# A change to a kernel

A Trainium2 kernel in Tile. Each change is traced through the code before it is run; then its result is given, and at the end why.

## The inputs

From the reference program:

~~~python
D_MODEL = 1024
BATCH = 1
SEQ = 256
DEPTH = 2
N_BRANCH = 4
W_BRANCH = 256
NORM_EPS = 1e-6
S5_GROUP = 16
S5_GROUPS = W_BRANCH // S5_GROUP
S5_STATE = 64
ATT_HEADS = 4
ATT_DIM = W_BRANCH // ATT_HEADS
IDX_HEADS = 4
IDX_DIM = 32
TOPK_MAX = 256
Q_BLOCK = 128
ROPE_THETA = 10000.0
RG_BLOCKS = 4
RG_BDIM = W_BRANCH // RG_BLOCKS
RG_C = 8.0
CONV_WIDTH = 4
RW_HEADS = 4
RW_DIM = W_BRANCH // RW_HEADS
RW_DECAY_LORA = 32
RW_A_LORA = 32
RW_GATE_LORA = 64
RW_GN_EPS = 64e-5
RW_WIDTHS = (W_BRANCH, W_BRANCH, W_BRANCH, RW_DECAY_LORA, RW_A_LORA, RW_GATE_LORA)
RW_COLS = 3 * W_BRANCH + RW_DECAY_LORA + RW_A_LORA + RW_GATE_LORA
IN_WIDTHS = (W_BRANCH,
             W_BRANCH, W_BRANCH, W_BRANCH,
             IDX_HEADS * IDX_DIM, IDX_DIM, IDX_HEADS,
             W_BRANCH, W_BRANCH,
             RW_COLS)
D_IN = 6 * W_BRANCH + IDX_HEADS * IDX_DIM + IDX_DIM + IDX_HEADS + RW_COLS
N_EXPERTS = 16
N_GROUPS = 4
EXP_PER_GROUP = N_EXPERTS // N_GROUPS
TOP_K = 2
~~~

The reference program's inputs, by name, type and shape:

~~~text
x: float32 [1, 256, 1024]
c: float32 [1, 1024]
positions: int32 [1, 256]
ada_w: float32 [2, 1024, 6144]
ada_b: float32 [2, 6144]
mix_norm_g: float32 [2, 1024]
w_in: float32 [2, 1024, 2596]
gate_w: float32 [2, 1024, 4096]
gate_b: float32 [2, 4096]
branch_w: float32 [2, 4, 256, 1024]
out_w: float32 [2, 1024, 1024]
s5_lam_re: float32 [2, 16, 64]
s5_lam_im: float32 [2, 16, 64]
s5_log_step: float32 [2, 16]
s5_b_re: float32 [2, 16, 64, 16]
s5_b_im: float32 [2, 16, 64, 16]
s5_c_re: float32 [2, 16, 16, 64]
s5_c_im: float32 [2, 16, 16, 64]
s5_d: float32 [2, 256]
s5_glu_w: float32 [2, 256, 256]
s5_glu_b: float32 [2, 256]
rg_conv_w: float32 [2, 4, 256]
rg_conv_b: float32 [2, 256]
rg_wr: float32 [2, 4, 64, 64]
rg_br: float32 [2, 4, 64]
rg_wi: float32 [2, 4, 64, 64]
rg_bi: float32 [2, 4, 64]
rg_lam: float32 [2, 256]
rw_mu: float32 [2, 896]
rw_w0: float32 [2, 256]
rw_w_up: float32 [2, 32, 256]
rw_a0: float32 [2, 256]
rw_a_up: float32 [2, 32, 256]
rw_g_up: float32 [2, 64, 256]
rw_k_k: float32 [2, 256]
rw_k_a: float32 [2, 256]
rw_r_k: float32 [2, 4, 64]
rw_gn_w: float32 [2, 256]
rw_gn_b: float32 [2, 256]
ffn_norm_g: float32 [2, 1024]
router_w: float32 [1024, 16]
router_b: float32 [16]
exp_w1: float32 [2, 16, 1024, 512]
exp_w3: float32 [2, 16, 1024, 512]
exp_w2: float32 [2, 16, 512, 1024]
final_norm_g: float32 [1024]
~~~

## The kernel

This version passes the check below. Parts that the changes do not touch are left out, as marked.

~~~python
import math
from contextlib import ExitStack
import numpy as np
import concourse.bass as bass
import concourse.tile as tile
from concourse import mybir
from concourse.bass import ds
F32 = mybir.dt.float32
BF16 = mybir.dt.bfloat16
I32 = mybir.dt.int32
F32R = mybir.dt.float32r
AF = mybir.ActivationFunctionType
OP = mybir.AluOpType
AX = mybir.AxisListType
ET = mybir.EngineType
P = 128
L, D, T = 2, 1024, 256
W = 256
KT = D // P
NE, NPAIR, DE = 16, 8, 512
# ... lines 21 to 27 stand in the diff
PSB = dict(acc=3, mx=2, rw=3)
TM = (164, 256, 256, 256)
ROUND = 12582912.0
BIG, TINY = 1.0e30, 2.0 ** -126
MASKED = -3.0e38
TAKEN = -3.4e38
COLS = [("mix_g", 8), ("ffn_g", 8), ("gate_b", 32), ("lam_re", 8), ("lam_im", 8), ("log_step", 8),
# ... lines 35 to 50 left out
def emit(tc, I, out):
    with ExitStack() as ctx:
        _emit(ctx, tc, I, out)
def flat(ap):
    n = len(ap.shape)
    if n == 2:
        return ap
    names = " ".join("abcd"[: n - 1])
    return ap.rearrange(f"p {names} -> p ({names})")
def bc(ap, shape):
    return ap.to_broadcast(list(shape))
class Pages:
    def __init__(self, pool, name, n):
        self.tiles = [pool.tile([P, 2048], F32, tag=f"{name}{i}", name=f"{name}{i}") for i in range(n)]
        self.free_pages = list(range(n))
        self.slots = []
        self.used = {}
        self.owner = {}
    def page(self):
        i = self.free_pages.pop(0)
        return i
    def take(self, shape, dt=F32):
        n = 1
        for d in shape[1:]:
            n *= d
        k = (n + 511) // 512
        if k > 2:
            i = self.page()
            raw, own = self.tiles[i][:, 0:n], (i, None)
        else:
            got = None
            if k == 1:
                if not self.slots:
                    i = self.page()
                    self.used[i] = 0
                    self.slots += [(i, j) for j in range(4)]
                got = self.slots.pop(0)
            else:
                for q in self.slots:
                    if q[1] % 2 == 0 and (q[0], q[1] + 1) in self.slots:
                        got = q
                        self.slots.remove(q)
                        self.slots.remove((q[0], q[1] + 1))
                        break
                if got is None:
                    i = self.page()
                    self.used[i] = 0
                    self.slots += [(i, j) for j in range(2, 4)]
                    got = (i, 0)
            i, j = got
            self.used[i] += k
            raw, own = self.tiles[i][:, 512 * j:512 * j + n], (i, (j, k))
        if dt != F32:
            raw = raw.bitcast(dt)
            assert raw.shape[1] == n
        ap = raw
        if len(shape) > 2:
            names = "abcde"[: len(shape) - 1]
            ap = raw.rearrange(f"p ({' '.join(names)}) -> p {' '.join(names)}", **dict(zip(names, shape[1:])))
        self.owner[id(ap)] = (ap, own)
        return ap
    def free(self, *aps):
        for ap in aps:
            _, (i, s) = self.owner.pop(id(ap))
            if s is None:
# ... lines 116 to 119 left out
            self.used[i] -= k
            if not self.used[i]:
                self.slots = [q for q in self.slots if q[0] != i]
                self.free_pages.append(i)
def _emit(ctx, tc, I, out):
    nc = tc.nc
    V, S, G, PE = nc.vector, nc.scalar, nc.gpsimd, nc.tensor
    const = ctx.enter_context(tc.tile_pool(name="const", bufs=1))
    small = ctx.enter_context(tc.tile_pool(name="small", bufs=2))
    psp = ctx.enter_context(tc.tile_pool(name="psp", bufs=1, space=bass.MemoryType.PSUM))
    hH, hL = (const.tile([P, 2048], F32R, tag=n, name=n) for n in ("h_hi", "h_lo"))
    R = Pages(const, "ring", NR)
    M = Pages(const, "page", NM)
    uid = [0]
    def ct(name, shape, dt=F32):
        return const.tile(list(shape), dt, tag=name, name=name)
    def sm(tag, shape, dt=F32, bufs=2):
        uid[0] += 1
        return small.tile(list(shape), dt, tag=tag, name=f"{tag}_{uid[0]}", bufs=bufs)
    def wt(tag):
        uid[0] += 1
        return small.tile([P, 1024], F32R, tag=tag, name=f"{tag}_{uid[0]}", bufs=NW)
    def pt(tag, shape):
# ... lines 143 to 149 stand in the diff
        plan, k, ng, seen = [], 0, len(groups), [0] * 4
        for c in PLAN:
            if c.isdigit():
                plan += adas[k:k + ng] + [("gate", l, seen[int(c)], int(c))]
                k += ng
                seen[int(c)] += 1
            else:
                plan.append(("br", l, "abcd".index(c)))
        return plan
    for kt in range(KT):
        order.append((("ada", 0, 0, kt), I["ada_w"][0, 0, kt], 2048))
        if kt == XAT:
            order.append((("x",), I["x"].rearrange("(a p) d -> p a d", p=P), None))
    for l in range(L):
# ... lines 164 to 167 left out
        for b, n in enumerate(TM):
            order.append((("tm", l, b), I["w_tm"][l, b], KT * n))
        for b in range(3):
            order.append((("fm", l, b), I["w_fm"][l, b], 2048))
        for key in fill_plan(l):
            order.append((key, I[{"br": "branch"}.get(key[0], key[0]) + "_w"][key[1:]], 2048))
        for k2 in range(4):
            order.append((("out", l, k2), I["out_w"][l, k2], 2048))
        for pr in range(NPAIR + 1):
            if pr < NPAIR:
                order.extend((("w13", l, pr, kt), I["w13"][l, pr, kt], 2048) for kt in range(KT))
            if pr:
                order.extend((("w2", l, pr - 1, ft), I["w2"][l, pr - 1, ft], 2048) for ft in range(4))
    def issue():
        key, src, n = order[state["next"]]
        if n is None:
            state["next"] += 1
            t = M.take(list(src.shape))
            nc.sync.dma_start(t, src)
            loaded[key] = (t, M)
            return True
        pages = R if R.free_pages else M if state["wide"] and len(M.free_pages) > state["keep"] else None
        if pages is None:
            return False
        state["next"] += 1
        t = pages.take([P, 2048])
        nc.sync.dma_start(t[:, :n], src[:, :n])
        loaded[key] = (t, pages)
        return True
# ... lines 197 to 203 stand in the diff
    def get(key):
        if key not in loaded:
            ahead()
        return loaded[key][0]
    def done(*keys):
        for key in keys:
            t, pages = loaded.pop(key)
            pages.free(t)
        ahead()
# ... lines 213 to 218 stand in the diff
    for l in range(L):
        c = ct(f"cols{l}", [P, NCOL])
        nc.scalar.dma_start(c, I["cols"][l])
        cols.append(c)
    def col(l, name, i=0, n=1):
        o = COL[name][0] + i
        return cols[l][:, o:o + n]
    pos_i = ct("pos_i", [P, 2], I32)
    nc.scalar.dma_start(pos_i, I["pos"])
    freq = ct("freq", [P, 48])
    nc.scalar.dma_start(freq, row("freq", 48))
    rtb = ct("rtb", [P, NE])
    nc.scalar.dma_start(rtb, row("router_b", NE))
    rtw = ct("rtw", [P, KT, NE])
    nc.scalar.dma_start(rtw, I["router_w"])
    rel = M.take([P, P])
    G.iota(rel, pattern=[[1, P]], base=0, channel_multiplier=-1, allow_small_or_imprecise_dtypes=True)
    identr = ct("identr", [P, P], F32R)
    V.tensor_scalar(identr, rel, 0.0, None, op0=OP.is_equal)
    ident = identr.bitcast(F32)
    before = ct("before", [P, P], BF16)
    V.tensor_scalar(before, rel, 0.0, None, op0=OP.is_gt)
    M.free(rel)
    ones_b = ct("ones_b", [P, P], BF16)
    V.memset(ones_b, 1.0)
    blk1 = ct("blk1", [P, P])
# ... lines 245 to 247 left out
    slots, t = ct("slots", [P, 2 * P], BF16), M.take([P, 2 * P])
    G.iota(t, pattern=[[1, 2 * P]], base=0, channel_multiplier=0, allow_small_or_imprecise_dtypes=True)
# ... lines 250 to 252 left out
    G.iota(ti, pattern=[[1, 64]], base=0, channel_multiplier=0)
    for j in range(2):
        G.iota(si[64 * j:64 * j + 64], pattern=[[0, 64]], base=0, channel_multiplier=1)
    m2 = ct("m2", [P, 2, 64])
    V.tensor_tensor(m2[:, 0], ti, si, OP.is_gt)
    V.tensor_tensor(m2[:, 1], ti, si, OP.is_ge)
    eye = ct("eye", [P, 64])
    V.tensor_tensor(eye, ti, si, OP.is_equal)
    V.tensor_tensor(si, ti, si, OP.bitwise_xor)
    lev = ct("lev", [P, 6, 64], BF16)
    for k in range(6):
        V.tensor_scalar(ti, si, k, None, op0=OP.logical_shift_right)
        V.scalar_tensor_tensor(lev[:, k], ti, 1.0, m2[:, 0], op0=OP.is_equal, op1=OP.mult)
    M.free(si, ti)
    code16 = ct("code16", [P, NE])
    G.iota(code16, pattern=[[-1, NE]], base=NE, channel_multiplier=0, allow_small_or_imprecise_dtypes=True)
    ebase = ct("ebase", [P, NE])
    for e0, b_ in ((0, 32), (8, 96)):
        G.iota(ebase[:, e0:e0 + 8], pattern=[[P, 8]], base=b_, channel_multiplier=0, allow_small_or_imprecise_dtypes=True)
    tie = ct("tie", [P, 4, 4])
# ... lines 273 to 276 left out
    cw_c = ct("cw_c", [P, 1])
# ... lines 278 to 281 left out
        V.tensor_scalar(i, a.bitcast(I32), 1, None, op0=OP.logical_shift_right)
# ... lines 283 to 290 left out
    def rsqrt1(o, a, tag):
        i, t, h = sm(tag + "i", [P, 1], I32), sm(tag + "t", [P, 1]), sm(tag + "h", [P, 1])
        V.tensor_scalar(i, a.bitcast(I32), 1, None, op0=OP.logical_shift_right)
        V.tensor_scalar(h, a, -0.5, None, op0=OP.mult)
        V.tensor_scalar(i, i, -1.0, float(0x5F3759DF), op0=OP.mult, op1=OP.add)
        y = i.bitcast(F32)
        for k in range(3):
            V.tensor_scalar(t, y, y, h, op0=OP.mult, op1=OP.mult)
            nx = o if k == 2 else sm(tag + f"y{k}", [P, 1])
            V.scalar_tensor_tensor(nx, t, 1.5, y, op0=OP.add, op1=OP.mult)
            y = nx
    def mean_square(t, s0, s1, u):
        V.tensor_scalar(u, s0, 1.0 / D, 1e-6, op0=OP.mult, op1=OP.add)
        V.scalar_tensor_tensor(t, s1, 1.0 / D, u, op0=OP.mult, op1=OP.add)
# ... lines 305 to 332 left out
        V.tensor_scalar(q, q, 1.0, None, op0=OP.add)
# ... lines 334 to 369 left out
        V.tensor_scalar(p, p, 1.0, None, op0=OP.add)
        V.tensor_scalar(n, n, 127.0, 8388608.0, op0=OP.add, op1=OP.mult)
# ... lines 372 to 374 left out
    def log1p_twice(o, q, t, s):
        V.tensor_scalar(o, q, 2.0, None, op0=OP.add)
        V.reciprocal(o, o)
        V.tensor_tensor(o, o, q, OP.mult)
        V.tensor_tensor(t, o, o, OP.mult)
        V.tensor_scalar(s, t, 4.0 / 17, 4.0 / 15, op0=OP.mult, op1=OP.add)
        for c in (13, 11, 9, 7, 5, 3):
            V.tensor_tensor(s, s, t, OP.mult)
            V.tensor_scalar(s, s, 4.0 / c, None, op0=OP.add)
# ... lines 384 to 395 stand in the diff
    G.memset(ones_f, 1.0)
    def ada(l, g, kt):
        early = (l, g) in EARLY
        if kt == 0:
            b = M.take([P, 512])
            G.memset(b, 0.0)
            nc.scalar.dma_start(b[0:P:32, :], I["ada_b"][l, g])
            part[l, g] = b, pt("acc", [P, 512]) if early else M.take([P, 2048])
        b, p = part[l, g]
        w = get(("ada", l, g, kt))
        if early:
            for j in range(4):
                PE.matmul(p[32 * j:32 * j + 32, :], csil[:, kt, :], w[:, 512 * j:512 * j + 512],
                          start=kt == 0, stop=kt == KT - 1)
        else:
            for j in range(4):
                js = slice(512 * j, 512 * j + 512)
                if kt == 0:
                    S.activation(p[:, js], w[:, js], AF.Copy, scale=csil[:, kt, 0:1])
                else:
                    V.scalar_tensor_tensor(p[:, js], w[:, js], csil[:, kt, 0:1], p[:, js], op0=OP.mult, op1=OP.add)
        done(("ada", l, g, kt))
        if kt == KT - 1:
            if not early:
                a, p = p, pt("acc", [P, 512])
# ... lines 421 to 432 left out
    def ada_rows(o, r, j0):
        for j in range(2):
            p = pt("mx", [P, 512])
            q = slice(32 * (j0 + j), 32 * (j0 + j) + 1)
            PE.matmul(p, ones_f[q, :], r[q, :], start=True, stop=True)
            S.activation(o[:, 512 * j:512 * j + 512], p, AF.Copy, scale=0.5)
    def mod_values(l, g, r):
        o = ada_cols(r)
        if g < 2:
            sh = sm(f"shift{g}", [P, KT])
            V.tensor_copy(sh, flat(o[:, 2 * g:2 * g + 2, :]))
            mod[l, "shift", g] = sh
        if g != 1:
            sc = sm(f"scale{g}", [P, KT])
            j = 2 if g == 0 else 0
            V.scalar_tensor_tensor(sc, flat(o[:, j:j + 2, :]), 1.0, col(l, "mix_g" if g == 0 else "ffn_g", 0, 8),
                                   op0=OP.add, op1=OP.mult)
            mod[l, "scale", g // 2] = sc
# ... lines 451 to 454 left out
        if g == 2:
            rs, t = sm("rtws", [P, KT, NE], F32, 1), M.take([P, KT, NE])
            V.tensor_tensor(rs, rtw, bc(mod[l, "scale", 1][:, :, None], [P, KT, NE]), OP.mult)
            V.tensor_tensor(t, rtw, bc(mod[l, "shift", 1][:, :, None], [P, KT, NE]), OP.mult)
            p = pt("mx", [P, NE])
            for kt in range(KT):
                PE.matmul(p, ones_f, t[:, kt], start=kt == 0, stop=kt == KT - 1)
# ... lines 462 to 464 left out
            mod[l, "router"] = rs, rb
    def gate_rows(l, i):
        r = mod[l, "rows", i]
        o = M.take([P, 2, 512])
        ada_rows(flat(o), r, 2 * i)
        M.free(r)
        return flat(o), o
    def squares(ss, x, a, f):
        q = M.take([P, 512])
# ... lines 474 to 482 stand in the diff
    def norms(x):
        ss = square_sums()
        for a in range(2):
            for f in range(2):
                squares(ss, x, a, f)
        return [rstd(ss, a) for a in range(2)]
    def modT(x, rs, sc, sh, put):
        def one(kt, o, p):
            if kt % 2:
                S.activation(o, p, AF.Identity, scale=sc[:, kt:kt + 1], bias=sh[:, kt:kt + 1])
# ... lines 493 to 495 left out
        for a in range(2):
            S.activation(xh[a][0], x[:, a, 0:512], AF.Copy, scale=rs[a])
            V.tensor_scalar(xh[a][1], x[:, a, 512:D], rs[a], None, op0=OP.mult)
        for k2 in range(KT // 2):
# ... lines 500 to 507 left out
    def halves(hi, lo, a):
        S.activation(hi, a, AF.Copy)
        V.tensor_tensor(lo, a, hi.bitcast(F32), OP.subtract)
    def modT_halves(x, rs, sc, sh):
        def put(k2, p, one):
# ... lines 513 to 515 left out
            halves(hH[:, 512 * k2:512 * k2 + 512], hL[:, 512 * k2:512 * k2 + 512], flat(t))
            M.free(t)
        modT(x, rs, sc, sh, put)
    def hs(h, kt, a=None):
        return h[:, T * kt:T * kt + T] if a is None else h[:, T * kt + P * a:T * kt + P * a + P]
    def chunks(key, n):
        w = get(key)
        for c in range(2):
            hi, lo = wt("whi"), wt("wlo")
            halves(hi[:, :4 * n], lo[:, :4 * n], w[:, 4 * n * c:4 * n * c + 4 * n])
            if c:
                done(key)
            yield 4 * c, hi, lo
    def three(p, kt, wh, wl, first, last, a=None):
        for i, (w, h) in enumerate(((wh, hH), (wh, hL), (wl, hH))):
            x_ = hs(h, kt, a)
            f = dict(start=first and i == 0, stop=last and i == 2)
            if a is None:
# ... lines 534 to 536 left out
    def feat_steps(p, key, nb):
        n = nb * P
        for k0, hi, lo in chunks(key, n):
            for b in range(nb):
                for k in range(4):
                    q = slice(n * k + P * b, n * k + P * b + P)
                    three(p[:, b], k0 + k, hi[:, q], lo[:, q], b + k0 + k == 0, b + k0 + k == nb - 1 + KT - 1)
                    if k % 2:
                        yield
    def feat_mm(key, nb):
        p = pt("acc", [P, nb, T])
        for _ in feat_steps(p, key, nb):
            pass
        return p
    posf = ct("posf", [P, 2])
# ... lines 552 to 556 left out
    sins, coss = ct("sins", [P, 96 + NS]), ct("coss", [P, 96 + NS])
    rsin, rcos = (t[:, 0:96].rearrange("p (a f) -> p a f", a=2) for t in (sins, coss))
    sn5, cs5 = (t[:, 96:96 + NS].rearrange("p (l j) -> p l j", l=L) for t in (sins, coss))
    s5r = ct("s5r", [P, L, 8])
    s5c = ct("s5c", [P, L, 2, 8])
    rgsp = ct("rgsp", [P, L, 2])
    rghb = ct("rghb", [P, L, 4])
    hgb = ct("hgb", [P, L, 32])
    def prep():
        sh, s3 = [P, NS], [P, L, 8]
        lre, lim, a, b, sn, cs = (sm(f"s5p{k}", s3, F32, 1) for k in range(6))
        ne = NS + 2 * L
        ei, eo = sm("prei", [P, ne], F32, 1), sm("preo", [P, ne], F32, 1)
        lam = sm("prla", [P, 2 * L], F32, 1)
        for l in range(L):
            V.tensor_copy(ei[:, 8 * l:8 * l + 8], col(l, "log_step", 0, 8))
            V.tensor_copy(lam[:, 2 * l:2 * l + 2], col(l, "rg_lam", 0, 2))
            V.tensor_copy(lim[:, l], col(l, "lam_im", 0, 8))
            V.tensor_copy(lre[:, l], col(l, "lam_re", 0, 8))
        V.scalar_tensor_tensor(ei[:, NS:ne], lam, -1.0, lam, op0=OP.mult, op1=OP.min)
        exp_acc(eo, ei, [P, ne])
        st = eo[:, 0:NS].rearrange("p (l j) -> p l j", l=L)
        V.tensor_tensor(ang[:, 96:96 + NS], flat(lim), eo[:, 0:NS], OP.mult)
        V.tensor_tensor(a, lre, st, OP.mult)
        sincos(sins, coss, ang, [P, 96 + NS])
        M.free(ang)
        exp_acc(flat(s5r), flat(a), sh)
        V.tensor_tensor(cs, cs5, s5r, OP.mult)
        V.tensor_scalar(cs, cs, -1.0, None, op0=OP.add)
        V.tensor_tensor(sn, sn5, s5r, OP.mult)
        den, ls = st, ei[:, 0:NS].rearrange("p (l j) -> p l j", l=L)
        V.tensor_tensor(a, lre, lre, OP.mult)
        V.tensor_tensor(b, lim, lim, OP.mult)
        V.tensor_tensor(den, a, b, OP.add)
        V.reciprocal(den, den)
        V.tensor_tensor(a, cs, lre, OP.mult)
        V.tensor_tensor(b, sn, lim, OP.mult)
        V.tensor_tensor(a, a, b, OP.add)
        V.tensor_tensor(a, a, den, OP.mult)
        V.tensor_tensor(b, sn, lre, OP.mult)
        V.tensor_tensor(ls, cs, lim, OP.mult)
        V.tensor_tensor(b, b, ls, OP.subtract)
        V.tensor_tensor(b, b, den, OP.mult)
        for l in range(L):
            V.tensor_copy(s5c[:, l, 0], a[:, l])
            V.tensor_copy(s5c[:, l, 1], b[:, l])
        t1, t2 = sm("prt1", [P, 2 * L], F32, 1), sm("prt2", [P, 2 * L], F32, 1)
        log1p_twice(flat(rgsp), eo[:, NS:ne], t1, t2)
        V.tensor_scalar(lam, lam, -2.0, 0.0, op0=OP.mult, op1=OP.max)
        V.tensor_tensor(flat(rgsp), flat(rgsp), lam, OP.add)
        for l in range(L):
            V.tensor_scalar(rghb[:, l, 0:2], col(l, "rg_br", 0, 2), 0.5, None, op0=OP.mult)
            V.tensor_scalar(rghb[:, l, 2:4], col(l, "rg_bi", 0, 2), 0.5, None, op0=OP.mult)
            V.tensor_scalar(hgb[:, l], col(l, "gate_b", 0, 32), 0.5, None, op0=OP.mult)
    def s5_tables(l, tabs):
        cs, sn = M.take([P, 8, T]), M.take([P, 8, T])
        tt = M.take([P, 8, P])
        G.memset(cs[:, :, 0:1], 1.0)
        G.memset(sn[:, :, 0:1], 0.0)
        ec, es = cs5[:, l], sn5[:, l]
        n = 1
        while n < T:
            t1, sh = tt[:, :, 0:n], [P, 8, n]
            ecb, esb = bc(ec[:, :, None], sh), bc(es[:, :, None], sh)
            c0, s0, c1, s1 = cs[:, :, 0:n], sn[:, :, 0:n], cs[:, :, n:2 * n], sn[:, :, n:2 * n]
            G.tensor_tensor(t1, s0, esb, OP.mult)
            G.tensor_tensor(c1, c0, ecb, OP.mult)
            G.tensor_tensor(c1, c1, t1, OP.subtract)
            G.tensor_tensor(t1, c0, esb, OP.mult)
            G.tensor_tensor(s1, s0, ecb, OP.mult)
            G.tensor_tensor(s1, s1, t1, OP.add)
            if 2 * n < T:
                e2 = sm("s5e2", [P, 2, 8])
                t2 = sm("s5t2", [P, 8])
                G.tensor_tensor(t2, es, es, OP.mult)
                G.tensor_tensor(e2[:, 0], ec, ec, OP.mult)
                G.tensor_tensor(e2[:, 0], e2[:, 0], t2, OP.subtract)
                G.tensor_tensor(t2, ec, es, OP.mult)
                G.tensor_scalar(e2[:, 1], t2, 2.0, None, op0=OP.mult)
                ec, es = e2[:, 0], e2[:, 1]
            n *= 2
            yield
        M.free(tt)
        tabs += [cs, sn]
    B2, C8 = [P, 2, T], [P, 8, 64]
    def others(l, m, tabs, brs):
        dp = {}
        yield from dsa_in(l, dp)
        u, X, gt = M.take(B2), M.take(B2), M.take(B2)
        for b, o in enumerate((u, X, gt)):
            S.activation(o, feat_mm(("fm", l, b), 2), AF.Copy)
            yield
        state["fill"] = True
        yield from dsa(l, dp, brs)
        while not tabs:
            yield
        yield from s5(l, u, m, tabs, brs)
        yield from rglru(l, X, gt, m, brs)
    def idb(j):
        return ident[64 * j:64 * j + 64, 64 * j:64 * j + 64]
    def each(lhs, rhs):
        p = pt("rw", C8)
        for c in range(8):
            for j in range(2):
                q = slice(64 * j, 64 * j + 64)
                PE.matmul(p[q, c, :], lhs(q, c), rhs(q, c), start=True, stop=True)
        return p
    def rwkv(l, m, brs):
# ... lines 665 to 708 left out
        S.activation(d, d, AF.Tanh, scale=CW, bias=cw_c)
        V.tensor_scalar(d, d, 1.0, None, op0=OP.add)
# ... lines 711 to 720 left out
        S.activation(av, av, AF.Copy, scale=0.5, bias=0.5)
# ... lines 722 to 754 left out
        be = M.take(C8)
# ... lines 756 to 766 left out
        PE.matmul(flat(pbo), blk1, flat(bo), start=True, stop=True)
# ... lines 768 to 867 left out
        mean, var, rs = sm("rwmu", [P, 8]), sm("rwvar", [P, 8]), sm("rwrs", [P, 8])
# ... lines 869 to 887 left out
        brs[3] = o
# ... lines 889 to 1016 left out
        brs[1] = o
# ... lines 1018 to 1020 left out
        S.activation(q, q, AF.Copy, scale=0.044715, bias=1.0)
        V.tensor_tensor(q, q, y, OP.mult)
        S.activation(q, q, AF.Tanh, scale=math.sqrt(2.0 / math.pi))
        V.scalar_tensor_tensor(o, q, 1.0, y, op0=OP.add, op1=OP.mult)
        M.free(q)
    def s5(l, u, m, tabs, brs):
# ... lines 1027 to 1041 left out
        py = pt("mx", B2)
        for blk in range(2):
            ww = []
            for j in range(4 * blk, 4 * blk + 4):
                q = slice(32 * (j % 4), 32 * (j % 4) + 32)
# ... lines 1047 to 1051 left out
                z, z2, w = (M.take(B2) for _ in range(3))
                V.tensor_tensor(z, pbu, csb, OP.mult)
                V.tensor_tensor(z2, pbu, snb, OP.mult)
                G.tensor_tensor(z[:, 0], z[:, 0], z2[:, 1], OP.add)
                G.tensor_tensor(z[:, 1], z[:, 1], z2[:, 0], OP.subtract)
# ... lines 1057 to 1059 left out
                G.tensor_tensor(z2, w, snb, OP.mult)
# ... lines 1061 to 1087 left out
        for h in range(2):
            S.activation(o[:, h], pg[:, h], AF.Tanh, scale=0.25, bias=hb[:, h:h + 1])
        V.scalar_tensor_tensor(o, o, 1.0, g2, op0=OP.add, op1=OP.mult)
        V.tensor_scalar(o, o, 0.25, None, op0=OP.mult)
        M.free(g2, cs, sn)
        brs[0] = o
        yield
    def rglru(l, X, gt, m, brs):
        xc = M.take(B2)
        for h in range(2):
            S.activation(xc[:, h], X[:, h], AF.Identity, scale=col(l, "conv_w", 6 + h), bias=col(l, "conv_b", h))
# ... lines 1099 to 1104 left out
        for nm, o0 in (("rg_wr", 0), ("rg_wi", 2)):
            w = m(nm).rearrange("p (b c) -> p b c", b=2)
            p = pt("mx", B2)
            for b in range(2):
                for j in range(2):
                    q = slice(64 * j, 64 * j + 64)
                    PE.matmul(p[q, b, :], w[q, b, :], xc[q, b, :], start=True, stop=True)
            t = M.take(B2)
            for h in range(2):
                S.activation(t[:, h], p[:, h], AF.Tanh, scale=0.5, bias=rghb[:, l, o0 + h:o0 + h + 1])
# ... lines 1115 to 1117 left out
        for h in range(2):
            S.activation(tr[:, h], tr[:, h], AF.Tanh, scale=rgsp[:, l, h:h + 1], bias=rgsp[:, l, h:h + 1])
        Rr = M.take(B2)
        V.tensor_scalar(Rr, tr, 1.0, None, op0=OP.add)
# ... lines 1122 to 1124 left out
        V.scalar_tensor_tensor(xc, ti_, 1.0, xc, op0=OP.add, op1=OP.mult)
# ... lines 1126 to 1134 left out
        V.scalar_tensor_tensor(o, o, 0.5, g2, op0=OP.mult, op1=OP.mult)
        M.free(gt, g2)
        brs[2] = o
    s3 = [P, 2, NE]
    def fill(l, brs, mix):
        ts, gates, late = {}, 0, 1
        for key in fill_plan(l):
            if key[0] == "ada":
                ada(*key[1:])
                yield
            elif key[0] == "br":
                n = key[2]
                while brs[n] is None:
                    yield
                yield from merge(key, brs[n], ts, mix, gates == 16 and late)
                M.free(brs[n])
                late += gates == 16
            else:
                dp, n = key[2:]
                gates += 1
                while len(M.free_pages) < state["spare"] and not M.slots:
                    yield
                t = ts[n, dp] = M.take(B2)
                p = pt("acc", B2)
                yield from feat_steps(p, key, 2)
                for b in range(2):
                    i = 8 * n + 2 * dp + b
                    S.activation(t[:, b], p[:, b], AF.Tanh, scale=0.5, bias=hgb[:, l, i:i + 1])
    def merge(key, br, ts, mix, late):
        w = get(key).rearrange("p (k c) -> p k c", k=2)
        if late:
            bh, bl = (h[:, 2048 - 512 * late:2560 - 512 * late].rearrange("p (k t) -> p k t", k=2) for h in (hH, hL))
            halves(bh, bl, br)
        for dp in range(4):
            p = pt("acc", B2)
# ... lines 1170 to 1172 left out
            for b in range(2):
                for kt in range(2):
# ... lines 1175 to 1178 left out
                    else:
                        o = T * dp + P * b
                        PE.matmul(p[:, b], w[:, kt, o:o + P], br[:, kt], start=kt == 0, stop=kt == 1)
            if dp == (2 if late else 3):
                done(key)
            t = ts.pop((key[2], dp))
            V.scalar_tensor_tensor(t, t, 1.0, p, op0=OP.add, op1=OP.mult)
            if dp in mix:
                G.tensor_tensor(mix[dp], mix[dp], t, OP.add)
# ... lines 1188 to 1191 left out
    def mix_halves(mix, dp):
        q = slice(512 * dp, 512 * dp + 512)
        halves(hH[:, q], hL[:, q], flat(mix[dp]))
        M.free(mix[dp])
    def out_proj(l, x):
        keys = [("out", l, k2) for k2 in range(4)]
        gate1, g1 = gate_rows(l, 0)
        rs, rb = mod[l, "router"]
        lg = sm("molg", s3, F32, 1)
        banks, ss, plg = {}, sm("ss", [P, 2, 2]), [pt("rw", [P, NE]) for _ in range(2)]
# ... lines 1202 to 1206 left out
        def product(h, k2, tiles, wh, wl):
            for a in tiles:
                if k2 == 0:
                    banks[a, h] = pt("acc", [P, 512])
# ... lines 1211 to 1215 left out
        def add(a, h):
            xT = M.take([P, 4, P])
            hs = slice(512 * h, 512 * h + 512)
            t = M.take([P, 512])
            V.tensor_tensor(t, banks[a, h], gate1[:, hs], OP.mult)
            (V if a or h else G).tensor_tensor(x[:, a, hs], x[:, a, hs], t, OP.add)
            S.activation(t, x[:, a, hs], AF.Square, accum_out=ss[:, h, a:a + 1])
            M.free(t)
            p = pt("mx", [P, 4, P])
            for c in range(4):
                PE.transpose(p[:, c], x[:, a, 512 * h + P * c:512 * h + P * c + P], ident)
            V.tensor_copy(xT, p)
            for c in range(4):
                PE.matmul(plg[a], xT[:, c], rs[:, 4 * h + c], start=h + c == 0, stop=h + c == 4)
            M.free(xT)
# ... lines 1231 to 1237 stand in the diff
        def values(a, r):
            q = slice(D * a, D * a + D)
            S.activation(hH[:, q], x[:, a], AF.Copy, scale=r)
            V.scalar_tensor_tensor(hL[:, q], x[:, a], r, hH[:, q].bitcast(F32), op0=OP.mult, op1=OP.subtract)
        todo = [(h, k2) for h in range(2) for k2 in range(4)]
        after = {4: (0, 0), 5: (1, 0)}
        have = [halved(*todo[0])]
        for i, (h, k2) in enumerate(todo[:-2]):
            have.append(halved(*todo[i + 1]))
            product(h, k2, (0, 1), *have.pop(0))
# ... lines 1248 to 1267 left out
    def route(l, lg):
        sg, bi = sm("mosg", s3, F32, 1), sm("mobi", s3, F32, 1)
        V.tensor_scalar(sg, lg, 0.5, 0.5, op0=OP.mult, op1=OP.add)
# ... lines 1271 to 1276 left out
        V.tensor_reduce(flat(gs), pairs, AX.X, OP.max)
# ... lines 1278 to 1281 left out
        V.tensor_scalar(gh, flat(gr), 0.0, None, op0=OP.is_equal)
        oh = sm("mooh", [P, 2, 2, NE], F32, 1)
        ghb, g4 = bc(gh[:, :, None], [P, 8, 4]), [oh[:, i].rearrange("p a (g e) -> p (a g) e", e=4) for i in range(2)]
# ... lines 1285 to 1300 left out
        sid, wts = sm("mosid", [P, 2, 2]), sm("mow", [P, 2, 2])
        V.tensor_tensor(t4, oh, bc(sl[:, None], sh4), OP.mult)
        V.tensor_reduce(sid, t4, AX.X, OP.add)
        cnt, sel = sm("mocnt", [P, NE], F32, 1), sm("mosel", [P, 3, NPAIR], F32, 1)
        regi = sm("moregi", [P, NPAIR + 1], I32)
        V.tensor_copy(cnt, pk[:, 2])
        V.tensor_scalar(sel[:, 0], cnt[:, 8:16], 32.0, None, op0=OP.is_gt)
        V.tensor_scalar(regi[:, 0:NPAIR], sel[:, 0], 1024.0, None, op0=OP.mult)
# ... lines 1309 to 1311 left out
        V.tensor_reduce(sel[:, 0, 0:1], flat(sel[:, 1:3]), AX.X, OP.max)
        V.tensor_copy(regi[:, NPAIR:NPAIR + 1], sel[:, 0, 0:1])
        dn, u4 = sm("modn", [P, 2], F32, 1), M.take([P, 2, 2, NE])
        V.tensor_tensor(u4, oh, bc(sg[:, None], sh4), OP.mult)
        V.tensor_reduce(wts, u4, AX.X, OP.add)
        M.free(u4)
        V.tensor_tensor(dn, wts[:, 0], wts[:, 1], OP.add)
        V.reciprocal(dn, dn)
        V.tensor_tensor(wts, wts, bc(dn[:, None, :], [P, 2, 2]), OP.mult)
        used, ok = sm("mowu", [P, 2, 2]), sm("mook", [P, 1])
        V.tensor_scalar(ok, sel[:, 0, 0:1], -1.0, 1.0, op0=OP.mult, op1=OP.add)
        V.tensor_scalar(used, wts, ok, None, op0=OP.mult)
        return oh, sid, wts, used, regi
    def swiglu(h1, h3):
        a, b = M.take([P, 512]), M.take([P, 512])
        S.activation(a, h1, AF.Tanh, scale=0.5)
        V.scalar_tensor_tensor(b, a, 1.0, h1, op0=OP.add, op1=OP.mult)
        V.tensor_tensor(b, b, h3, OP.mult)
        M.free(a)
        return b
    def turn(b, tag="rw"):
        p = pt(tag, [P, 4, P])
        for c in range(4):
            PE.transpose(p[:, c, :], b[:, P * c:P * c + P], ident)
        gT = M.take([P, 4, P])
        S.activation(gT, p, AF.Copy)
        M.free(b)
        return gT
    def gather(l, pp, sid, wts, o):
        sc, sh = mod[l, "scale", 1], mod[l, "shift", 1]
        both = wt("whi")
        oh, ohT = (both[:, o:o + 512].rearrange("p (a s) -> p a s", a=2) for o in (0, 512))
        sp = sid
        if pp:
            sp = sm("mosp", [P, 2, 2])
            V.tensor_scalar(sp, sid, -256.0 * pp, None, op0=OP.add)
        for a in range(2):
            V.tensor_scalar(oh[:, a], slots, sp[:, 0, a:a + 1], None, op0=OP.is_equal)
            V.scalar_tensor_tensor(oh[:, a], slots, sp[:, 1, a:a + 1], oh[:, a].bitcast(F32), op0=OP.is_equal, op1=OP.add)
        xg = o["xg"] = M.take([P, KT, 2 * P])
        for kt in range(KT):
            p = pt("mx", [P, 2 * P])
            for i, (a, h) in enumerate(((0, hH), (0, hL), (1, hH), (1, hL))):
                PE.matmul(p, h[:, D * a + P * kt:D * a + P * kt + P], oh[:, a], start=i == 0, stop=i == 3)
            if kt % 2:
                S.activation(xg[:, kt], p, AF.Identity, scale=sc[:, kt:kt + 1], bias=sh[:, kt:kt + 1])
            else:
                V.tensor_scalar(xg[:, kt], p, sc[:, kt:kt + 1], sh[:, kt:kt + 1], op0=OP.mult, op1=OP.add)
            yield
        cw, t = M.take([P, 2, 2 * P]), M.take([P, 2, 2 * P])
# ... lines 1362 to 1368 stand in the diff
            for a in range(2):
                PE.matmul(p[:, i, P * a:P * a + P], oh[:, a, P * i:P * i + P], identr, start=True, stop=True)
        S.activation(ohT, p, AF.Copy)
        p = pt("rw", [P, 2])
        for i in range(2):
            for a in range(2):
                PE.matmul(p[:, i:i + 1], cw[:, a, P * i:P * i + P], ones_f[:, 0:1], start=a == 0, stop=a == 1)
        V.tensor_copy(w, p)
        M.free(t, cw)
    def combine(x, oh, yh, yl, ss=None):
        for a in range(2):
            for f in range(2):
                fs = slice(512 * f, 512 * f + 512)
                p = pt("acc", [P, 512])
                for y in (yh, yl):
                    PE.matmul(p, oh[:, P * a:P * a + P], y[:, fs], start=y is yh, stop=y is yl)
# ... lines 1385 to 1391 stand in the diff
            steps = None
            if i == 0:
                o = packs[pp] = {}
                steps = gather(l, pp, sid, used, o)
            rv = nc.values_load(regi[0:1, pr:pr + 1], engines=[ET.PE], min_val=0, max_val=1024,
                                skip_runtime_bounds_check_because="it is 1024 times a comparison's result")
            offs = regs[pr] = (rv, 0, 0, 1024)
            hh = [pt("rw" if i else "acc", [P, 512]) for _ in range(2)]
            for kt in range(KT):
                if steps:
                    next(steps)
                xg = packs[pp]["xg"]
                w = get(("w13", l, pr, kt))
                for f in range(2):
                    for g in range(4):
                        PE.matmul(hh[f][32 * g:32 * g + 32, :], xg[:, kt, P * i + 32 * g:P * i + 32 * g + 32],
                                  w[:, ds(offs[g] + 512 * f, 512)], start=kt == 0, stop=kt == KT - 1)
                done(("w13", l, pr, kt))
            if steps:
# ... lines 1411 to 1416 stand in the diff
            gT = turn(hidden.pop(pr), "acc" if i else "rw")
            yp = [pt("mx", [P, 512]) for _ in range(2)]
            for ft in range(4):
                w = get(("w2", l, pr, ft))
                for f in range(2):
                    for g in range(4):
                        PE.matmul(yp[f][32 * g:32 * g + 32, :], gT[:, ft, 32 * g:32 * g + 32],
# ... lines 1424 to 1429 stand in the diff
                V.scalar_tensor_tensor(t, yp[f], o["w"][:, i:i + 1], gate2[:, fs], op0=OP.mult, op1=OP.mult)
                halves(yh[:, fs], yl[:, fs], t)
                M.free(t)
# ... lines 1433 to 1451 stand in the diff
        def put(k2, p, one):
            for k in range(2):
                one(2 * k2 + k, hT[:, 2 * k2 + k], p[:, k])
        modT(x, rs, mod[l, "scale", 1], mod[l, "shift", 1], put)
        comb, t = sm("decb", s3, F32, 1), sm("det", s3, F32, 1)
        for a in range(2):
            V.tensor_scalar(comb[:, a], oh[:, 0, a], wts[:, 0, a:a + 1], None, op0=OP.mult)
            V.scalar_tensor_tensor(comb[:, a], oh[:, 1, a], wts[:, 1, a:a + 1], comb[:, a], op0=OP.mult, op1=OP.add)
        code = sm("deco", [P, 1], F32, 1)
        V.memset(code, float(NE))
        with tc.For_i(0, NPAIR, 1) as it:
            for s_ in range(2):
                cc, oe, wc = sm("decc", [P, 1], F32, 1), sm("deoe", [P, NE], F32, 1), sm("dewc", [P, 2], F32, 1)
                V.tensor_scalar(cc, code, -8.0 * s_, None, op0=OP.add)
                V.tensor_scalar(oe, code16, cc, None, op0=OP.is_equal)
                V.tensor_tensor(t, comb, bc(oe[:, None, :], s3), OP.mult)
                V.tensor_reduce(wc, t, AX.X, OP.add)
                for a in range(2):
                    hh = [pt("acc", [P, 512]) for _ in range(2)]
                    for kt in range(KT):
                        w = M.take([P, 1024])
                        nc.sync.dma_start(w, I["w13"][l, ds(it, 1), kt, :, 1024 * s_:1024 * s_ + 1024].rearrange("o p c -> (o p) c"))
                        for f in range(2):
                            PE.matmul(hh[f], hT[:, kt, P * a:P * a + P], w[:, 512 * f:512 * f + 512],
                                      start=kt == 0, stop=kt == KT - 1)
                        M.free(w)
                    gT = turn(swiglu(hh[0], hh[1]))
                    yp = [pt("mx", [P, 512]) for _ in range(2)]
                    for ft in range(4):
                        w = M.take([P, 1024])
                        nc.sync.dma_start(w, I["w2"][l, ds(it, 1), ft, :, 1024 * s_:1024 * s_ + 1024].rearrange("o p c -> (o p) c"))
                        for f in range(2):
                            PE.matmul(yp[f], gT[:, ft], w[:, 512 * f:512 * f + 512], start=ft == 0, stop=ft == 3)
                        M.free(w)
                    M.free(gT)
                    for f in range(2):
                        y = M.take([P, 512])
                        fs = slice(512 * f, 512 * f + 512)
                        V.tensor_tensor(y, yp[f], gate2[:, fs], OP.mult)
                        V.scalar_tensor_tensor(x[:, a, fs], y, wc[:, a:a + 1], x[:, a, fs], op0=OP.mult, op1=OP.add)
                        M.free(y)
            V.tensor_scalar(code, code, -1.0, None, op0=OP.add)
# ... lines 1494 to 1511 stand in the diff
            steps += 1
# ... lines 1513 to 1521 stand in the diff
            pass
        done(("mats", l))
        for dp in range(4):
            mix_halves(mix, dp)
# ... lines 1526 to 1539 stand in the diff
    o = {}
    o["c"] = f("c").reshape(KT, P).T
    o["x"] = f("x").reshape(T, D)
    o["pos"] = f("positions").reshape(2, P).T
    o["ada_w"] = f("ada_w").reshape(L, KT, P, 3, 2048).transpose(0, 3, 1, 2, 4)
    o["ada_b"] = f("ada_b").reshape(L, 3, 4, 512)
    w = f("w_in")
    u, q, k, v, iq, ik, iw, rx, rg, rw = np.split(w, np.cumsum([256, 256, 256, 256, 128, 32, 4, 256, 256]), axis=-1)
    def feat(a, nb):
        n = a.shape[-1] // nb
        return a.reshape(L, KT, P, nb, n).transpose(0, 3, 2, 1, 4).reshape(L, nb, P, KT * n)
# ... lines 1551 to 1555 left out
    for b, a in enumerate((np.concatenate([iq, ik, iw], axis=-1), q, k, v)):
        tm[:, b, :, :KT * a.shape[-1]] = feat(a, 1)[:, 0]
    o["w_tm"] = tm
    o["w_fm"] = np.stack([feat(a, 1)[:, 0] for a in (u, rx, rg)], axis=1)
    gw = f("gate_w").reshape(L, KT, P, 4, 4, 256)
    o["gate_w"] = gw.transpose(0, 4, 3, 2, 1, 5).reshape(L, 4, 4, P, 2048)
    o["branch_w"] = f("branch_w").reshape(L, 4, 2, P, D).transpose(0, 1, 3, 2, 4).reshape(L, 4, P, 2048)
    o["out_w"] = f("out_w").reshape(L, 4, 2, P, D).transpose(0, 1, 3, 2, 4).reshape(L, 4, P, 2048)
    w1 = f("exp_w1").reshape(L, 2, NPAIR, KT, P, DE)
    w3 = f("exp_w3").reshape(L, 2, NPAIR, KT, P, DE)
    o["w13"] = np.stack([w1, w3], axis=0).transpose(1, 3, 4, 5, 2, 0, 6).reshape(L, NPAIR, KT, P, 2048)
    o["w2"] = f("exp_w2").reshape(L, 2, NPAIR, 4, P, D).transpose(0, 2, 3, 4, 1, 5).reshape(L, NPAIR, 4, P, 2048)
    o["router_w"] = f("router_w").reshape(KT, P, NE).transpose(1, 0, 2)
    o["router_b"] = f("router_b")
    o["final_g"] = f("final_norm_g")
# ... lines 1571 to 1610 left out
def kernel(**inputs):
# ... lines 1612 to 1615 left out
    I = {k[3:]: nc.dram_tensor(k, a.shape, mybir.dt.from_np(a.dtype), kind="ExternalInput").ap() for k, a in arrays.items()}
    out = nc.dram_tensor("out", (T, D), F32, kind="ExternalOutput").ap()
# ... lines 1618 to 1620 left out
    return r.results[0]["out"].reshape(1, T, D)
~~~

## The check

Each version is built for the chip and then run in the instruction-level simulator with its race detector on. The run must end, and the outputs must be finite and agree with the reference within bounds. A version can fail by a data race, a semaphore race, a deadlock, NaN or inf, wrong values, a read of memory that it has not written, or a refusal by the build. The simulator fills memory that was never written with NaN and refuses most reads of bytes that still belong to an earlier tile. Tile gives a tile its slot at its first write; tiles of one tag take their slots in the order in which the code first writes them, while other ready work may be reordered; a deadlock over slots is found when the kernel is built.

## Change 1, to the kernel above

~~~diff
--- before.py
+++ after.py
@@ -21,7 +21,7 @@
 EARLY = [(0, 0), (1, 0)]
 NW = 2
 NR, NM = 5, 15
-KEEP = 1
+KEEP, FREE0 = 1, 6
 FILL, SPARE = (2, 2, 2, 2, 1, 3, 3), 2
 XAT, MAT_AT = 3, 3
 PLAN = "1311330100b0322d22ac"
@@ -143,7 +143,7 @@
         uid[0] += 1
         return psp.tile(list(shape), F32, tag=tag, name=f"{tag}_{uid[0]}", bufs=PSB[tag])
     order, loaded = [], {}
-    state = dict(next=0, wide=False)
+    state = dict(next=0, wide=True, keep=FREE0)
     def fill_plan(l):
         groups = [(l, 1), (l, 2)] + ([(l + 1, 0)] if l + 1 < L else [])
         adas = [("ada", ll, g, kt) for ll, g in groups for kt in range(KT)]
@@ -197,7 +197,7 @@
     def ahead():
         while state["next"] < len(order):
             key = order[state["next"]][0]
-            if state["wide"] and key[0] not in ("br", "out", "w13", "w2", "gate", "ada"):
+            if state["wide"] and key[0] not in ("br", "out", "w13", "w2", "gate", "ada", "x"):
                 state["wide"] = False
             if not issue():
                 break
@@ -213,6 +213,12 @@
     cin = ct("cin", [P, KT])
     nc.scalar.dma_start(cin, I["c"])
     ahead()
+    csil = ct("csil", [P, KT, 32])
+    G.memset(csil, 0.0)
+    cth = ct("cth", [P, KT])
+    S.activation(cth, cin, AF.Tanh, scale=0.5)
+    V.scalar_tensor_tensor(cth, cth, 1.0, cin, op0=OP.add, op1=OP.mult)
+    lead = V.tensor_scalar(csil[:, :, 0], cth, 0.5, None, op0=OP.mult)
     def row(name, n):
         return bass.AP(tensor=I[name].tensor, offset=I[name].offset, ap=[[0, P], [1, n]])
     cols = []
@@ -384,12 +390,6 @@
         V.tensor_tensor(s, s, t, OP.mult)
         V.tensor_scalar(s, s, 4.0, None, op0=OP.add)
         V.tensor_tensor(o, s, o, OP.mult)
-    csil = ct("csil", [P, KT, 32])
-    G.memset(csil, 0.0)
-    cth = ct("cth", [P, KT])
-    S.activation(cth, cin, AF.Tanh, scale=0.5)
-    V.scalar_tensor_tensor(cth, cth, 1.0, cin, op0=OP.add, op1=OP.mult)
-    V.tensor_scalar(csil[:, :, 0], cth, 0.5, None, op0=OP.mult)
     mod = {}
     part = {}
     ones_f = ct("ones_f", [P, P])
@@ -474,9 +474,9 @@
         S.activation(q, x[:, a, 512 * f:512 * f + 512], AF.Square, accum_out=ss[a][:, f:f + 1])
         M.free(q)
     def rstd(ss, a):
-        t, r, u = sm(f"ss1{a}", [P, 1]), sm(f"rstd{a}", [P, 1]), sm(f"ss0{a}", [P, 1])
+        t, r, u = sm(f"ss1{a}", [P, 1]), sm(f"rstd{a}", [P, 1]), sm("ssu", [P, 1])
         mean_square(t, ss[a][:, 0:1], ss[a][:, 1:2], u)
-        rsqrt1(r, t, f"rs{a}")
+        rsqrt1(r, t, "rs1")
         return r
     def square_sums():
         return [sm(f"ss{a}", [P, 2]) for a in range(2)]
@@ -1231,7 +1231,7 @@
         def logits(a):
             u, t, r, q = sm("ssu", [P, 1]), sm("sst", [P, 1]), sm("rstd", [P, 1]), slice(D * a, D * a + D)
             mean_square(t, ss[:, 0, a:a + 1], ss[:, 1, a:a + 1], u)
-            rsqrt1(r, t, f"rs{a}")
+            rsqrt1(r, t, "rs1")
             V.scalar_tensor_tensor(lg[:, a], plg[a], r, rb, op0=OP.mult, op1=OP.add)
             S.activation(lg[:, a], lg[:, a], AF.Tanh, scale=0.5)
             return r
@@ -1362,7 +1362,7 @@
         for a in range(2):
             V.tensor_scalar(t[:, a], slots, sp[:, 0, a:a + 1], wts[:, 0, a:a + 1], op0=OP.is_equal, op1=OP.mult)
             V.tensor_scalar(cw[:, a], slots, sp[:, 1, a:a + 1], wts[:, 1, a:a + 1], op0=OP.is_equal, op1=OP.mult)
-        G.tensor_tensor(cw, cw, t, OP.add)
+        V.tensor_tensor(cw, cw, t, OP.add)
         p, w = pt("rw", [P, 2, 2 * P]), sm("moslw", [P, 2])
         o.update(oh=ohT, w=w)
         for i in range(2):
@@ -1385,7 +1385,8 @@
                 V.tensor_tensor(x[:, a, fs], x[:, a, fs], p, OP.add)
                 if ss:
                     squares(ss, x, a, f)
-    def experts(l, x, oh, sid, wts, used, regi, gate2):
+    scaled = {}
+    def experts(l, x, oh, sid, wts, used, regi, gate2, beside):
         packs, regs, hidden, outs = {}, {}, {}, {}
         def first(pr):
             i, pp = pr % 2, pr // 2
@@ -1411,6 +1412,11 @@
                 next(steps, None)
             else:
                 M.free(xg)
+            if pr == NPAIR - 1:
+                ov = nc.values_load(regi[0:1, NPAIR:NPAIR + 1], min_val=0, max_val=1,
+                                    skip_runtime_bounds_check_because="it is a comparison's result")
+                with tc.If(ov > 0):
+                    dense(l, x, oh, wts, gate2)
             hidden[pr] = swiglu(hh[0], hh[1])
         def second(pr):
             i, o, offs = pr % 2, packs[pr // 2], regs.pop(pr)
@@ -1424,6 +1430,8 @@
                                   w[:, ds(offs[g] + 512 * f, 512)], start=ft == 0, stop=ft == 3)
                 done(("w2", l, pr, ft))
             M.free(gT)
+            if pr == NPAIR - 1:
+                combine(x, *outs.pop(pr - 1))
             yh, yl = wt("wlo"), wt("wlo")
             for f in range(2):
                 fs, t = slice(512 * f, 512 * f + 512), M.take([P, 512])
@@ -1433,19 +1441,31 @@
             outs[pr] = o["oh"][:, i], yh, yl
         first(0)
         for pr in range(NPAIR):
+            if pr == NPAIR - 4:
+                state["keep"] = KEEP + 3
+            if pr == NPAIR - 3:
+                for _ in beside:
+                    pass
+                if l + 1 == L:
+                    fin = scaled["g"] = flat(M.take([P, 2, 512]))
+                    nc.scalar.dma_start(fin, row("final_g", D))
             if pr + 1 < NPAIR:
                 first(pr + 1)
-            if pr:
-                combine(x, *outs.pop(pr - 1))
-            if pr == NPAIR - 1:
-                ov = nc.values_load(regi[0:1, NPAIR:NPAIR + 1], min_val=0, max_val=1,
-                                    skip_runtime_bounds_check_because="it is a comparison's result")
-                with tc.If(ov > 0):
-                    dense(l, x, oh, wts, gate2)
+                if pr:
+                    combine(x, *outs.pop(pr - 1))
             second(pr)
         ss = square_sums()
         combine(x, *outs.pop(NPAIR - 1), ss)
-        return [rstd(ss, a) for a in range(2)]
+        if l + 1 < L:
+            return [rstd(ss, a) for a in range(2)]
+        rs = [None] * 2
+        for a, n in ((0, 2), (1, 1)):
+            for f in range(n):
+                fs = slice(512 * f, 512 * f + 512)
+                scaled[a, f] = M.take([P, 512])
+                V.tensor_tensor(scaled[a, f], x[:, a, fs], fin[:, fs], OP.mult)
+            rs[a] = rstd(ss, a)
+        return rs
     def dense(l, x, oh, wts, gate2):
         rs = norms(x)
         hT = M.take([P, KT, T])
@@ -1494,18 +1514,23 @@
         M.free(hT)
     x = get(("x",))
     rs = norms(x)
+    tables = {l: [] for l in range(L)}
     for kt in range(KT):
         ada(0, 0, kt)
-    prep()
     for l in range(L):
         modT_halves(x, rs, mod[l, "scale", 0], mod[l, "shift", 0])
+        if l == 0:
+            prep()
         def m(name):
             o, n = MAT[name]
             return get(("mats", l))[:, o:o + n]
         brs, mix = [None] * 4, {}
         state["fill"], state["spare"] = False, SPARE
-        tabs = []
-        chains = [rwkv(l, m, brs), others(l, m, tabs, brs), s5_tables(l, tabs)]
+        mixers = ExitStack()
+        if l == 0:
+            mixers.enter_context(tc.issue_after(lead.ins))
+        tabs = tables[l]
+        chains = [rwkv(l, m, brs), others(l, m, tabs, brs)] + ([] if tabs else [s5_tables(l, tabs)])
         fl = fill(l, brs, mix)
         steps = 0
         while chains:
@@ -1513,9 +1538,10 @@
             for c in list(chains):
                 if next(c, chains) is chains:
                     chains.remove(c)
-                if state["fill"] and len(chains) < 3:
+                if state["fill"] and tabs:
                     for _ in range(FILL[min(steps // 8, 6)]):
                         next(fl, None)
+        mixers.close()
         state["spare"] = 0
         state["wide"], state["keep"] = True, KEEP
         for _ in fl:
@@ -1526,14 +1552,15 @@
         lg = out_proj(l, x)
         gate2, g2 = gate_rows(l, 1)
         oh, sid, wts, used, regi = route(l, lg)
-        rs = experts(l, x, oh, sid, wts, used, regi, gate2)
+        rs = experts(l, x, oh, sid, wts, used, regi, gate2, s5_tables(l + 1, tables[l + 1]) if l + 1 < L else ())
         M.free(g2)
-    fin = flat(M.take([P, 2, 512]))
-    nc.scalar.dma_start(fin, row("final_g", D))
     for a in range(2):
         for f in range(2):
             fs = slice(512 * f, 512 * f + 512)
-            V.scalar_tensor_tensor(x[:, a, fs], x[:, a, fs], rs[a], fin[:, fs], op0=OP.mult, op1=OP.mult)
+            if a and f:
+                V.scalar_tensor_tensor(x[:, a, fs], x[:, a, fs], rs[a], scaled["g"][:, fs], op0=OP.mult, op1=OP.mult)
+            else:
+                S.activation(x[:, a, fs], scaled[a, f], AF.Copy, scale=rs[a])
             nc.sync.dma_start(out[P * a:P * a + P, fs], x[:, a, fs])
 def layout(i):
     f = lambda n: np.asarray(i[n])
~~~

### Trace

1. The hunks in order.
- `KEEP, FREE0 = 1, 6`; `state` starts `wide=True, keep=FREE0`: the first `ahead()` may borrow M pages.
- `"x"` joins the keys that keep `wide` on.
- The `csil`/`cth` block moves up behind `ahead()`; its last instruction is named `lead`.
- `rstd`, `logits`: tags `ssu` and `rs1*` are shared by a = 0, 1 (pool `small`, bufs 2).
- `gather`: the `cw` add goes from G to V.
- `experts`: new `scaled`, `beside`; the `If`/`dense` block moves into `first(7)`; `combine(6)` moves into `second(7)` (tags `wlo`, `acc`); `keep` becomes 4 at pr 4; the M take of `fin` moves in, and the `scaled[a, f]` are new M takes.
- `prep()` moves after `modT_halves`; `tables`; `tc.issue_after(lead.ins)` for layer 0; fill condition `tabs`.
- Final scaling: three of four pieces on S from `scaled`.

2. Can the wide prefetch empty M at the start? `issue` uses R (5 pages) for ada kt 0 to 3, M for x (after kt == XAT = 3), R for kt 4. Kt 5, 6, 7 go to M, since 14, 13, 12 > 6. The next keys sit partly in lines 164 to 167, left out; at `tm` at the latest `wide` turns false. About 11 pages stay free and never fewer than 6 through this path. `done` frees through the stored `pages`, so the borrowed pages return to M.

3. The `csil` block reads `cin`, written by the DMA two lines above, and uses `ct`, G, S, V, all defined at the head of `_emit`. The memset of `csil` precedes the column write as before. `issue_after(lead.ins)` adds edges from later V instructions to an early V instruction that depends only on `cin`, the Tanh and the memset, so no cycle runs through it.

4. `prep()` now follows `modT_halves` of layer 0. It writes `sins`, `coss`, `s5r`, `s5c`, `rgsp`, `rghb`, `hgb`. The printed `ada`, `mod_values` and `modT` read none of them. The generators `rwkv`, `others`, `s5_tables` first run in the `while chains` loop, after `prep()`. Every read has its writer earlier in trace order.

5. Shared small tags. In `rsqrt1`, `rs1i`, `rs1t`, `rs1h`, `rs1y0`, `rs1y1` are each dead when the call ends; `ssu` is dead after `mean_square`. A third allocation needs one of the two before it released, whose readers are earlier V instructions. In `rstd` the result `r` keeps its tag `rstd{a}`. Two slots suffice.

6. `V.tensor_tensor(cw, cw, t, OP.add)`: both fp32 SBUF from partition 0, written by the V lines above. Legal, and same quadrant.

7. Trace order in `experts`, NPAIR = 8: first(0); pr 0: first(1), second(0); pr 1: first(2), combine(0), second(1); pr 6: first(7) with the If, combine(5), second(6); pr 7: second(7) with combine(6) inside, then combine(7). Each `outs` key 0 to 7 is popped once. `wlo` has NW = 2 slots: in second(7), combine(6) reads `yh`, `yl` of pair 6 before `wt("wlo")` takes them again, and needs only `acc`, where `gT` from `turn(..., "acc")` is already copied out. `yp` waits in `mx` for its V read after combine(6), which takes no `mx`. No cycle.

8. Does the `If` inside first(7) starve a tag? For pr 7, i = 1, so `hh` holds 2 of the 3 `rw` banks across the block; `swiglu` reads them only after it. Inside, `turn(swiglu(...))` takes one `rw` tile at a time, s_ and a in sequence, each released after `S.activation(gT, p, AF.Copy)`: 2 + 1 = 3. `acc`: pair 6's `hh` were read by `swiglu` in first(6), combine(4) is finished; `dense` takes 2 of 3. `mx`: second(5)'s `yp` are read, 2 of 2 are free. Tags held by lines 500 to 507 of `modT` are left out. `wlo` and `whi` are held across, and the printed `dense` takes neither.

9. Is `dense` still right at the earlier place? It reads `x` before combine(5), (6), (7). With overflow, `ok` = 0 and `used` = 0, so `o["w"]` = 0 and the combines add zeros to `x`; without overflow the block is skipped. `x` at `norms(x)` is the same in both places.

10. M pages at trace time inside `dense`. Held at first(7) of layer 0: x 1, `cs` and `sn` 2 (after `M.free(tt)`), `g2` 2 slots, `hidden[6]` 1 slot; `xg` was freed in the `else`. Prefetch stops while free pages are 4 or fewer from pr 4 on. At pr 5, `s5_tables` takes 2 pages plus `tt` (1024 words, 2 slots): free may fall to 1 or 2. first(6) makes 8 `done` calls, each returning a page, and `ahead` re-borrows from M only above 4 free. Before pr 4, `keep` = 1 let M pages join R's 5; second(4), first(5), first(6), second(5), first(7) retire 32 keys, so all early borrows return and free settles at 4 or more. `dense` needs `hT` 1 page, and `w` (2 slots), `a`, `b`, `gT`, `y`, `xh`: about 2 pages. It fits in 4. By then w13 of the layer is spent and `ahead` drops `wide` at the next non-listed key.

11. `s5_tables(1)` reads `cs5`, `sn5` from `prep()`. It is run to the end, so `tables[1]` holds `cs`, `sn`; layer 1 omits the chain and `while not tabs` passes at once. These two pages are held from the start of layer 1's mixers; before, the same chain took them plus `tt` at step 1, so the peak is no higher. The fill now also runs with all chains alive in layer 1 once `state["fill"]` is set, equal to the old 2-of-3 case, as the tables chain ended after 8 steps. Gate tiles are guarded by `spare`; the rwkv takes are mostly left out, so that sum cannot be formed.

12. The tail. `fin` is bound at pr 5 when l + 1 == L, the only case that reads it. `((0, 2), (1, 1))` writes scaled (0,0), (0,1), (1,0); the final loop reads exactly those and uses `scaled["g"]` for (1,1). x·fin·rs equals x·rs·fin up to rounding. `S.activation(..., AF.Copy, scale=rs[a])` has the operand form of `modT`'s `xh` line: SBUF fp32 input, `[P, 1]` scale. It overwrites `x` after the squares and the V product read it, which Tile tracks. `M.free(g2)` follows the takes, so no slot is shared. Three slots need at most one page, available after the last key.

13. Weighing: no step ends in a fault. The riskiest places are the `If` entered with two `rw` banks live, closed by `PSB["rw"] = 3` with `turn` holding one tile at a time, and M's supply in `dense`, closed by `state["keep"] = KEEP + 3`. The page peak of layer 1's mixers rests on lines left out. The version is expected to pass.

Verdict before the run: it passes the check (chance of passing: 66 in 100).

### Result

The version deadlocked.

~~~text
DeadlockException: Deadlock detected!
Tile rw_583_5480 (needed by I-5347, BassTileConditionalBlock from kernel.py::1418) is waiting for a slot of tag 'rw' of pool 'psp' (bufs=3); only 2 of that tag's slots are held (by rw_551_5269, rw_552_5270), but this control-flow block can't start until as many are free as its body uses.
If the tiles on a line above must be live at the same time, raise bufs= for their tag or give some of them another tag.
  line 1645, in kernel: with tile.TileContext(nc) as tc:
~~~

## Trying a fix

The message names `rw_583_5480`, needed by conditional block I-5347, and two held tiles, `rw_551_5269` and `rw_552_5270`. They are likely the `hh` pair of `first(7)`, which takes two `rw` tiles for i = 1. The change put the `If` between the matmuls that fill them and `swiglu`, their only reader. `dense` calls `turn` for two `s_` and two `a`, so its body takes four `rw` tiles over three slots. Only one is free when the block must start, and the read that frees the others follows the block. Step 8 counted one live tile inside, not the slots reserved at entry. Both `hh` tiles must be read first. Running `swiglu` before the `If` does this and keeps the block in `first(7)`; `hh` in `acc` would only move the shortage.

~~~diff
--- before.py
+++ after.py
@@ -1413,4 +1413,5 @@
             else:
                 M.free(xg)
+            hidden[pr] = swiglu(hh[0], hh[1])
             if pr == NPAIR - 1:
                 ov = nc.values_load(regi[0:1, NPAIR:NPAIR + 1], min_val=0, max_val=1,
@@ -1418,5 +1419,4 @@
                 with tc.If(ov > 0):
                     dense(l, x, oh, wts, gate2)
-            hidden[pr] = swiglu(hh[0], hh[1])
         def second(pr):
             i, o, offs = pr % 2, packs[pr // 2], regs.pop(pr)
~~~

At the block all three `rw` slots can be free, and `acc` and `mx` have no printed tile whose reader comes later. The `wlo` pair of `outs[5]` stays held, but the printed `dense` takes none. The new cost is one 512-column M slot for `hidden[7]` across the block; at least four free pages should absorb it. Left-out lines of `modT`, and a later fault hidden by this build stop, remain the risk. A pass is likelier than not. Chance of passing: 77 in 100.

The patched version passed the check.

The patched version passed, so the printed order satisfies the slot rule at the block and no second fault showed in the check; it was not run on a chip. The patch cures the fault for the check. It keeps the `If` in `first(7)` and gives up only the placement of `swiglu` after the block. The forecast's count of free M pages rests partly on left-out lines, and the run shows only that the supply sufficed. Reading both `hh` tiles first is not the only mend, although the try says that it must be done: the printed lines also allow `dense` to call `turn` with the tag "acc", which would take its `rw` demand away if the left-out lines of `modT` take no `rw` tile.

## Why change 1 failed

The message gives the deciding rule: a control-flow block "can't start until as many are free as its body uses". Slots that would come free one at a time inside the body do not meet it, and a holder whose reader has to wait for the block cannot release its slot before entry. Before the change the `If` stood after `first(7)` had returned, so `swiglu` had already read both `hh` tiles and all three `rw` slots could be free at entry.

On a chip. The build stops while the instructions are being ordered, so no program exists and nothing reaches a chip.

The trace in hindsight. Step 8 asked the right question and closed it wrongly: "takes one `rw` tile at a time, s_ and a in sequence, each released after `S.activation(gT, p, AF.Copy)`: 2 + 1 = 3". It counted as in straight-line code and assumed, unchecked, that a control-flow block can start with one free slot and reuse it. The exposure was in print: `turn` with its default `rw` inside `tc.If` and `tc.For_i`, and two tiles carried across. Step 13 named this place among the riskiest and repeated the false closure. The patched version leaves the body's demand as it was and removes only the tiles carried across.

To carry over. When a control-flow block such as `tc.If` is placed or moved, or code is moved around one, list per pool tag the tiles written before it and read after it, and compare the free slots with all tiles of that tag the body takes, capped at `bufs`, not with the body's one-at-a-time peak.
